# A change to a kernel

A Trainium2 kernel in Tile for eight cores. Each change is traced through the code before it is run; then its result is given, and at the end why.

## The inputs

From the reference program:

~~~python
D_MODEL = 1024
BATCH = 1
SEQ = 1024
DEPTH = 1
N_META = 16
GRID_W = 64
M_HEADS = 4
M_DV = 256
M_DK = 128
M_INNER = M_HEADS * M_DV
M_CONV = 3
M_CHUNK = 64
NA_HEADS = 8
NA_DH = 64
NA_INNER = NA_HEADS * NA_DH
NA_WIN_H_MAX = 8
NA_WIN_W = 16
NA_SEG_W = NA_WIN_W
NA_REGION_W = 2 * NA_WIN_W
N_BRANCH = 2
D_FF = 4 * D_MODEL
EPS = 1e-6
NEG_LOG_GATE = -1e9
OFF_MX = 0
OFF_MO = OFF_MX + M_INNER
OFF_MG = OFF_MO + M_INNER
OFF_Q = OFF_MG + 4 * M_HEADS
OFF_K = OFF_Q + NA_INNER
OFF_V = OFF_K + NA_INNER
OFF_G = OFF_V + NA_INNER
D_IN_PROJ = OFF_G + N_BRANCH * D_MODEL
kernel_name = "hybrid_mlstm_natten_block"
_first_inputs = setup_float32
_narrow_inputs = setup_float32
~~~

The reference program's inputs, by name, type and shape, before any split over the cores:

~~~text
x: bfloat16 [1, 1024, 1024]
meta_tokens: bfloat16 [16, 1024]
norm1_g: bfloat16 [1024]
w_in: bfloat16 [1024, 5648]
mlstm_conv_w: bfloat16 [3, 1, 1024]
mlstm_conv_b: bfloat16 [1024]
mlstm_wq: bfloat16 [4, 256, 128]
mlstm_wk: bfloat16 [4, 256, 128]
mlstm_gate_b: bfloat16 [4, 4]
mlstm_norm_g: bfloat16 [4, 256]
mlstm_skip: bfloat16 [1024]
na_q_norm_g: bfloat16 [64]
na_k_norm_g: bfloat16 [64]
na_rpb: bfloat16 [8, 15, 31]
na_meta_bias: bfloat16 [8, 16]
w_branch_a: bfloat16 [1024, 1024]
w_branch_b: bfloat16 [512, 1024]
w_out: bfloat16 [1024, 1024]
norm2_g: bfloat16 [1024]
w_ff1: bfloat16 [1024, 4096]
w_ff2: bfloat16 [4096, 1024]
~~~

## The kernel

This version passes the check below. Parts that the changes do not touch are left out, as marked.

~~~python
import numpy as np
import ml_dtypes
import concourse.bass as bass
import concourse.tile as tile
from concourse import mybir
from contextlib import ExitStack
BF = mybir.dt.bfloat16
F32 = mybir.dt.float32
ACT = mybir.ActivationFunctionType
ALU = mybir.AluOpType
AX = mybir.AxisListType
NEG = -1.0e30
RG = [list(range(8))]
# ... lines 14 to 45 left out
C_ID, C_TF, C_TB, C_CM, C_FL, C_MP, C_END = 0, 128, 256, 384, 448, 450, 452
def kernel(tc: tile.TileContext, ins: dict, outs: list) -> None:
# ... lines 48 to 50 left out
    jj = pid % 2
# ... lines 52 to 58 left out
    with ExitStack() as es:
        P0 = es.enter_context(tc.sbuf_pool(name="P", bufs=1))
        WP = es.enter_context(tc.sbuf_pool(name="WP", bufs=11))
# ... lines 62 to 64 left out
        ps2 = es.enter_context(tc.psum_pool(name="ps2", bufs=1))
        P = fe.enter_context(tc.sbuf_pool(name="PF", bufs=1))
        T1 = fe.enter_context(tc.sbuf_pool(name="T1", bufs=1))
        T2 = fe.enter_context(tc.sbuf_pool(name="T2", bufs=2))
        def bank(dt=F32):
            return ps1.tile([128, 2048 // (4 if dt == F32 else 2)], dt, name="bk", tag="bk")
        def gbank():
            return psg.tile([128, 512], F32, name="gk", tag="gk")
# ... lines 73 to 78 left out
        identB = cb[:, 0:128]
        revB = cb[:, 128:256]
        big = lambda shape: WP.tile(list(shape), BF, name="wbig", tag="wbig")
# ... lines 82 to 101 left out
        mbB = P.tile([128, 16], BF, name="mbB")
# ... lines 103 to 106 left out
        w_xm, w_o = w_xo[:, 0], w_xo[:, 1]
        nc.sync.dma_start(out=w_xm, in_=w_in[:, :, bass.ds(hh * 256, 256)])
        nc.sync.dma_start(out=tz[:, :], in_=rpad[:])
        ct = P0.tile([128, C_END], F32, name="ct")
        nc.sync.dma_start(out=ct[:], in_=ctab[:, :])
        nc.sync.dma_start(out=w_o, in_=w_in[:, :, bass.ds(hh * 256 + OFF_O, 256)])
        wq = P.tile([128, 2, 128], BF, name="wq")
        wk = P.tile([128, 2, 128], BF, name="wk")
        nc.sync.dma_start(out=wq[:], in_=ins["mlstm_wq"].rearrange("h (c p) d -> p (h c) d", p=128))
        nc.sync.dma_start(out=wk[:], in_=ins["mlstm_wk"].rearrange("h (c p) d -> p (h c) d", p=128))
        B2 = P.tile([128, 14, 64], BF, name="B2")
# ... lines 118 to 133 left out
        onesF = P.tile([128, 128], F32, name="onesF")
# ... lines 135 to 138 left out
        wbv = ins["w_branch_b"].rearrange("(k p) n -> p k n", p=128)
        wov = ins["w_out"].rearrange("(k p) n -> p k n", p=128)
        w1v = ins["w_ff1"].rearrange("(k p) n -> p k n", p=128)
        w2v = ins["w_ff2"].rearrange("(k p) n -> p k n", p=128)
        def wload(pool, src, shape=(128, 8, 512), **kw):
            t = pool.tile(list(shape), BF, **(kw or dict(name="wbig", tag="wbig")))
            nc.sync.dma_start(out=t[:], in_=src)
            return t
        xTt = [big((128, 4, 1024)) for _ in range(2)]
        xTk = lambda k, sl: xTt[k // 4][:, k % 4, sl]
        wg = [wload(WP, w_in[:, :, OFF_G + i * 512:OFF_G + (i + 1) * 512]) for i in range(4)]
        wa = [wload(WP, wav[:, :, i * 512:(i + 1) * 512]) for i in range(2)]
        identF = ct[:, C_ID:C_ID + 128]
# ... lines 152 to 156 left out
        def rsqrt_act(dst, src, scale, bias, pp=128):
# ... lines 158 to 196 left out
        kT = P.tile([64, 1040], BF, name="kT")
        vna = P.tile([128, 8, 64], BF, name="vna")
        vmx = P.tile([16, 64], BF, name="vmx")
        vhalf = P.tile([80, 4, 64], BF, name="vhalf")
        G = P.tile([128, 9, 4], F32, name="G")
# ... lines 202 to 204 left out
        LF = P.tile([128, 64], F32, name="LF")
        LI = P.tile([128, 64], F32, name="LI")
        LP = P.tile([128, 64], F32, name="LP")
# ... lines 208 to 210 left out
        def post_a(pq, nt, pp, ep, nm):
            sq = T2.tile([128, 2, 128], F32, name="sqq")
# ... lines 213 to 223 left out
        def post_b(pq, nt, pp, sv, nm):
            qk = P.tile([128, nt, 128], BF, name=f"qk{nm}", tag="qk" if nt == 1 else f"qk{nm % 2}")
            nc.vector.tensor_tensor(out=qk[0:pp, 0:nt, :].rearrange("p t (g d) -> p t g d", d=64),
                                    in0=pq[0:pp, 0:nt, 0:128].rearrange("p t (g d) -> p t g d", d=64),
                                    in1=sv.rearrange("p (t g) -> p t g", g=2).unsqueeze(3).to_broadcast([pp, nt, 2, 64]), op=ALU.mult)
            return qk
        pqs = {}
        def tm_mm(u):
            pq = gbank()
            pq3 = pq[:, 0:392].rearrange("p (t n) -> p t n", t=2)
            for t in range(2):
                o0 = (2 * u + t) * 128
# ... lines 236 to 247 left out
        def tm_b(u):
            pqs[u] = post_b(pqs[u], 2, 128, svs[u], u)
        def tm_tr(u):
            qk = pqs[u]
            ptk = bank(BF)
            for t in range(2):
                nc.tensor.transpose(ptk[0:64, t * 128:(t + 1) * 128], qk[:, t, 0:64], identB)
                nc.tensor.transpose(ptk[0:64, 256 + t * 128:256 + (t + 1) * 128], qk[:, t, 64:128], identB)
            nc.scalar.activation(qT[:, u * 256:(u + 1) * 256].rearrange("p (b c) -> p b c", c=64)[:, :, ::-1],
                                 ptk[0:64, 0:256].rearrange("p (b c) -> p b c", c=64), ACT.Copy, scale=gqs[:])
            nc.vector.tensor_scalar(kT[:, 16 + u * 256:16 + (u + 1) * 256], ptk[0:64, 256:512], V(21, 64), None, op0=ALU.mult)
# ... lines 259 to 265 left out
        nc.vector.tensor_copy(w_tm[:, :, 192:196], w16[:].rearrange("p k (g h) -> p k g h", h=4)[:, :, :, bass.ds(hh, 1)].rearrange("p k g h -> p k (g h)"))
        tm_mm(0)
        tm_a(0)
        j1 = T2.tile([128, 1024], BF, name="sqa", tag="cva")
# ... lines 270 to 276 left out
        tm_b(0)
# ... lines 278 to 280 left out
        tm_b(1)
        nc.vector.tensor_scalar(xsm[:], xsm[:], rss[:], None, op0=ALU.mult)
        ptv = bank(BF)
        nc.tensor.transpose(ptv[:, 0:22], vrow[:], identB[0:22, 0:22])
        vf = P0.tile([128, 22], F32, name="vf")
        nc.vector.tensor_copy(vf[:], ptv[:, 0:22])
        V = lambda c, p=128: vf[0:p, c:c + 1]
        gqs = P.tile([64, 1], F32, name="gqs")
        nc.vector.tensor_scalar(gqs[:], V(20, 64), 0.125, None, op0=ALU.mult)
        tm_tr(0)
        x_sq(4)
        x_sq(5)
        pts = bank(BF)
        for k in range(8):
            nc.tensor.transpose(pts[:, k * 18:(k + 1) * 18], xsm[:, k * 128:(k + 1) * 128], identB[0:18, 0:18])
        nc.vector.tensor_tensor(out=xsT[:], in0=pts[:, 0:144].rearrange("p (k t) -> p k t", t=18),
# ... lines 297 to 302 stand in the diff
        dgw = P.tile([128, 6, 128], BF, name="dgw")
        for w in range(6):
            nc.vector.tensor_scalar(dgw[:, w, :], identB, V(8 + w), None, op0=ALU.mult)
        tm_mm(3)
        tm_a(2)
        rso = P.tile([128, 4], F32, name="rso")
        nc.vector.tensor_copy(rso[:], rsx[:, bass.ds(jj * 4, 4)])
        rsD = T1.tile([128, 4, 128], F32, name="rsD", tag="cvt")
        nc.vector.tensor_tensor(out=rsD[:], in0=identF.unsqueeze(1).to_broadcast([128, 4, 128]), in1=rso[:].unsqueeze(2).to_broadcast([128, 4, 128]), op=ALU.mult)
        xms = P.tile([128, 2, 21], BF, name="xms")
        xmT = P.tile([128, 2, 514], BF, name="xmT")
        nc.gpsimd.memset(xms[:], 0.0)
        pqm = bank()
        pqm3 = pqm[:, 0:196].rearrange("p (t n) -> p t n", t=1)
        for k in range(8):
            nc.tensor.matmul(pqm[0:16, 0:196], lhsT=xsT[:, k, 0:16], rhs=w_tm[:, k, :], start=(k == 0), stop=(k == 7))
        pvm = bank()
        for k in range(8):
            nc.tensor.matmul(pvm[64:80, 0:64], lhsT=xsT[:, k, 0:16], rhs=w_tm[:, k, 128:192], start=(k == 0), stop=(k == 7))
        pms = bank()
        for c in range(2):
            for k in range(8):
                nc.tensor.matmul(pms[:, c * 18:(c + 1) * 18], lhsT=w_xm[:, k, c * 128:(c + 1) * 128], rhs=xsT[:, k, :], start=(k == 0), stop=(k == 7))
        tm_g(2)
        nc.vector.tensor_copy(G[0:16, 0, :], pqm[0:16, 192:196])
        tm_g(3)
        nc.vector.tensor_tensor(out=G[:], in0=G[:], in1=gbB[:].unsqueeze(1).to_broadcast([128, 9, 4]), op=ALU.add)
        gt = P.tile([128, 9, 2], F32, name="gt")
        gf = G[:].rearrange("p t (d g) -> p t d g", g=2)[:, :, :, 1]
        gi = G[:].rearrange("p t (d g) -> p t d g", g=2)[:, :, :, 0]
# ... lines 333 to 338 stand in the diff
        nc.vector.tensor_copy(xms[:, :, 1:19], pms[:, 0:36].rearrange("p (c t) -> p c t", c=2))
        nc.gpsimd.tensor_copy(xmT[:, :, 0:1], xms[:, :, bass.ds(jj * 2 + 16, 1)])
        nc.gpsimd.tensor_copy(xmT[:, :, 513:514], xms[:, :, bass.ds(jj * 2 + 18, 1)])
        nc.vector.tensor_copy(vhalf[64:80, :, :], pvm[64:80, 0:64].unsqueeze(1).to_broadcast([16, 4, 64]))
        prs = ps2.tile([128, 1024], F32, name="pS", tag="pS")[:, 0:512]
        nc.tensor.matmul(prs, lhsT=onesF[:], rhs=rsD[:].rearrange("p a b -> p (a b)"), start=True, stop=True)
        rsB = P.tile([128, 512], F32, name="rsB")
        nc.scalar.activation(rsB[:], prs, ACT.Copy)
        xq = P0.tile([128, 8, 128], BF, name="xq")
        xqr = P.tile([128, 128], F32, name="xqr")
# ... lines 349 to 366 stand in the diff
        ms_ctx.enter_context(tc.manual_schedule(engines={mybir.EngineType.PE, mybir.EngineType.Activation, mybir.EngineType.DVE}))
        gT = P0.tile([128, 16, 128], BF, name="gT")
        ob = P0.tile([128, 8, 64], BF, name="ob")
        nst = {}
        def na1(u):
            r = 2 * u
            r0 = min(max(r - 4, 0), 8)
            nk = 576 if r in (4, 6, 8, 10) else 512
            n = nk + 16
            pS = ps2.tile([128, 1024], F32, name="pS", tag="pS")
            ql = qT[:, u * 128:(u + 1) * 128]
            nc.tensor.matmul(pS[:, 0:512], lhsT=ql, rhs=kT[:, 16 + r0 * 64:16 + r0 * 64 + 512], start=True, stop=True)
            if nk == 576:
                nc.tensor.matmul(pS[:, 512:576], lhsT=ql, rhs=kT[:, 16 + r0 * 64 + 512:16 + r0 * 64 + 576], start=True, stop=True)
            nc.tensor.matmul(pS[:, nk:n], lhsT=ql, rhs=kT[:, 0:16], start=True, stop=True)
            nst[u] = (pS, r0, nk, n)
        def na1b(u):
            r = 2 * u
            pS, r0, nk, n = nst[u]
            sc = T2.tile([128, 592], F32, name="sc")
            mx = T2.tile([128, 1], F32, name="mx")
            nc.vector.tensor_tensor_reduce(out=sc[:, 0:n], in0=pS[:, 0:n], in1=BT[r][:], scale=1.0, scalar=-3.0e38, op0=ALU.add, op1=ALU.max, accum_out=mx[:])
            nc.vector.tensor_scalar(mx[:], mx[:], -1.0, None, op0=ALU.mult)
            pr = T2.tile([128, 592], BF, name="pr")
            rs = T2.tile([128, 1], F32, name="rs")
            nc.scalar.activation(pr[:, 0:n], sc[:, 0:n], ACT.Exp, bias=mx[:], accum_out=rs[:])
# ... lines 393 to 399 stand in the diff
            m = n - 512
# ... lines 401 to 407 stand in the diff
            po = bank()
            for b in range(4):
                nc.tensor.matmul(po[:, 0:64], lhsT=pTs[:, b * 128:(b + 1) * 128], rhs=vna[:, r0 // 2 + b, :], start=(b == 0), stop=False)
            vl = vhalf[0:m, u - 2, :] if nk == 576 else vmx[:]
# ... lines 412 to 458 stand in the diff
            nc.vector.tensor_tensor(out=t[:], in0=pmt[:], in1=rsB[:], op=ALU.mult)
            nc.scalar.activation(oT[:, c, :], t[:], ACT.Tanh, scale=0.5)
        xo = P.tile([128, 2, 512], BF, name="xo")
        xmm = P.tile([128, 2, 16], BF, name="xmm")
        def conv_mm(src, c, n):
            pc = bank()
            for w in range(3):
                nc.tensor.matmul(pc[:, 0:n], lhsT=dgw[:, 2 * w + c, :], rhs=src[:, c, w:w + n], start=(w == 0), stop=(w == 2))
            a1 = T2.tile([128, 512], F32, name="cva", tag="cva")
            nc.vector.tensor_scalar(a1[:, 0:n], pc[:, 0:n], V(14 + c), None, op0=ALU.add)
            th = T1.tile([128, 512], F32, name="cvt", tag="cvt")
            nc.scalar.activation(th[:, 0:n], a1[:, 0:n], ACT.Tanh, scale=0.5)
# ... lines 471 to 513 stand in the diff
        nc.vector.tensor_copy(bnd[:, 2:3], carB[:, bass.ds(jj * 31 + 5, 1)])
        gsel = P.tile([128, 6], F32, name="gsel")
        nc.vector.tensor_scalar(gsel[:, 0:4], ac[:, bass.ds(jj * 36 + 1, 4)], bnd[:, 2:3], None, op0=ALU.subtract)
# ... lines 517 to 619 stand in the diff
            return psS
        def s_w(i, psS):
            for d in range(2):
                lo, hi = (i * 128, 512) if d == 0 else (0, (i + 1) * 128)
                t = Et[d][:, i, lo:hi]
                nc.vector.tensor_tensor(out=t, in0=psS[:, lo:hi], in1=t, op=ALU.mult)
        hT = P.tile([128, 2, 512], BF, name="hT")
        mst = {}
        def m1(tb):
            tsl = slice(tb * 128, (tb + 1) * 128)
            pns = []
            for d in range(2):
                pn = gbank()
                srcs = range(0, tb + 1) if d == 0 else range(tb, 4)
                for i in srcs:
                    nc.tensor.matmul(pn[:, 0:257], lhsT=Et[d][:, i, tsl], rhs=vv[:, i, :], start=(i == srcs[0]), stop=False)
                nc.tensor.matmul(pn[:, 0:257], lhsT=qw[d][:, tsl], rhs=CC[d][:], start=False, stop=True)
                pns.append(pn)
            mst[tb] = pns
        def m1b(tb):
            pns = mst[tb]
# ... lines 641 to 654 stand in the diff
            nc.gpsimd.tensor_scalar(hss[:], hss[:], 1.0 / 256, 1e-6, op0=ALU.mult, op1=ALU.add)
            powm(hss[:], 1)
            mst[tb] = (h, hss)
        def m2b(tb):
            h, hss = mst[tb]
            hn = T2.tile([128, 256], BF, name="hn")
            nc.vector.tensor_scalar(hn[:], h[:], hss[:], None, op0=ALU.mult)
            mst[tb] = hn
        def m3(tb):
            hn = mst[tb]
            pth = bank(BF)
# ... lines 666 to 755 stand in the diff
        W2 = es.enter_context(tc.sbuf_pool(name="W2", bufs=1, reuse_waits="tile"))
        x_own = W2.tile([128, 1024], BF, name="x_own")
        nc.scalar.dma_start(out=x_own[:], in_=x[bass.ds(pid * 128, 128), :])
        w1 += [wload(WP, w1v[:, :, i * 512:(i + 1) * 512]) for i in range(2, 6)]
        w1 += [wload(W2, w1v[:, :, i * 512:(i + 1) * 512], name=f"w1_{i}") for i in range(6, 8)]
        ya = W2.tile([128, 4, 256], BF, name="ya")
        nc.vector.tensor_copy(ya[:], rA[:].rearrange("p (h j) f -> p h j f", j=2)[:, :, bass.ds(jd, 1), :].rearrange("p h j f -> p h (j f)"))
        mixT = W2.tile([128, 8, 128], BF, name="mixT")
        ta_ = []
        for i in range(2):
            paa = bank()
# ... lines 767 to 770 left out
            nc.vector.scalar_tensor_tensor(out=t[:], in0=gT[:, i * 4:4 + i * 4, :].rearrange("p n t -> p (n t)"), scalar=1.0, in1=paa[:], op0=ALU.add, op1=ALU.mult)
            ta_.append(t)
        pyb = bank()
        for k in range(4):
            nc.tensor.matmul(pyb[:, k * 128:(k + 1) * 128], lhsT=rB[:, 2 * k:2 * k + 2, :].rearrange("p a b -> p (a b)"), rhs=revB, start=True, stop=True)
        ybT = W2.tile([128, 4, 128], BF, name="ybT")
        nc.vector.tensor_copy(ybT[:].rearrange("p a b -> p (a b)"), pyb[:])
        for i in range(2):
            pbb = bank()
            for n in range(4):
                for k in range(4):
                    nc.tensor.matmul(pbb[:, n * 128:(n + 1) * 128], lhsT=wb[:, k, i * 512 + n * 128:i * 512 + (n + 1) * 128], rhs=ybT[:, k, :], start=(k == 0), stop=(k == 3))
            tb_ = T3.tile([128, 512], F32, name="tmpb")
            nc.vector.scalar_tensor_tensor(out=tb_[:], in0=gT[:, 8 + i * 4:12 + i * 4, :].rearrange("p n t -> p (n t)"), scalar=1.0, in1=pbb[:], op0=ALU.add, op1=ALU.mult)
            nc.vector.tensor_tensor(out=mixT[:, i * 4:(i + 1) * 4, :].rearrange("p n t -> p (n t)"), in0=ta_[i][:], in1=tb_[:], op=ALU.add)
        w2 = {}
        w2s = lambda q, s: w2v[:, s * 16:(s + 1) * 16, q * 256:(q + 1) * 256]
        for i, (q, s) in enumerate([(q, s) for q in range(4) for s in range(2)]):
            if i < 5:
                w2[q, s] = wload(W2, w2s(q, s), (128, 16, 256), name=f"w2_{i}")
# ... lines 791 to 797 left out
        for i in range(2):
            sl = slice(i * 512, (i + 1) * 512)
# ... lines 800 to 823 left out
        of = W2.tile([128, 4, 256], BF, name="of")
        with tc.collective(replica_groups=RG, shared_outs=rO, sems=4) as cc:
            incs = []
            for q in range(4):
# ... lines 828 to 831 left out
                inc = cc.remote_dma_broadcast_einops(rO[q], of[:, q, :], remote_sem=cc.sems[q], repeat="R p f -> S p R f")
                cc.wait_inc(cc.sems[q], inc, acquire=[rO[q]])
        for q in range(4):
            nc.scalar.dma_start(out=out[:, q * 256:(q + 1) * 256].rearrange("(r p) f -> p r f", p=128), in_=rO[q])
~~~

## The check

Each version is built for the chip and then run in the instruction-level simulator with its race detector on. The run must end, and the outputs must be finite and agree with the reference within bounds. A version can fail by a data race, a semaphore race, a deadlock, NaN or inf, wrong values, a read of memory that it has not written, or a refusal by the build. The simulator fills memory that was never written with NaN and refuses most reads of bytes that still belong to an earlier tile. Tile gives a tile its slot at its first write; tiles of one tag take their slots in the order in which the code first writes them, while other ready work may be reordered; a deadlock over slots is found when the kernel is built.

## Change 1, to the kernel above

~~~diff
--- before.py
+++ after.py
@@ -297,6 +297,16 @@
                                 in1=g1[:].unsqueeze(2).to_broadcast([128, 8, 18]), op=ALU.mult)
         x_sq(6)
         x_sq(7)
+        cm = ct[:, C_CM:C_CM + 64]
+        BT = {}
+        def bt_make(r, s0, nr):
+            t = P.tile([128, nr * 64 + 16], BF, name=f"bt{r}")
+            nc.gpsimd.tensor_tensor(out=t[:, 0:nr * 64].rearrange("p (a b) -> p a b", b=64), in0=B2[:, s0 - 2:s0 - 2 + nr, :],
+                                    in1=cm.unsqueeze(1).to_broadcast([128, nr, 64]), op=ALU.add)
+            nc.gpsimd.tensor_copy(t[:, nr * 64:], mbB[:])
+            BT[r] = t
+        bt_make(0, 8, 8)
+        bt_make(2, 6, 8)
         x_stats(1)
         tm_mm(2)
         tm_tr(1)
@@ -333,6 +343,12 @@
         nc.scalar.activation(gt[:], gf, ACT.Abs)
         nc.scalar.activation(gt[:], gt[:], ACT.Exp, scale=-1.0)
         nc.scalar.activation(gt[:], gt[:], ACT.Ln, bias=1.0)
+        bt_make(4, 4, 9)
+        nc.gpsimd.memset(BT[4][0:64, 512:576], NEG)
+        nc.gpsimd.memset(BT[4][64:128, 0:64], NEG)
+        for r in (6, 8, 10):
+            BT[r] = BT[4]
+        bt_make(12, 4, 8)
         tm_a(3)
         svm = post_a(pqm3, 1, 16, None, "m")
         tm_b(2)
@@ -349,18 +365,7 @@
         nc.gpsimd.tensor_copy(xqr[:], rsB[:].rearrange("p (a b) -> p a b", b=128)[:, bass.ds(pid % 4, 1), :].rearrange("p a b -> p (a b)"))
         for e in range(2):
             nc.gpsimd.tensor_tensor(out=xq[:, 4 * e:4 * e + 4, :], in0=xTt[e][:, :, bass.ds(pid * 128, 128)], in1=xqr[:].unsqueeze(1).to_broadcast([128, 4, 128]), op=ALU.mult)
-        cm = ct[:, C_CM:C_CM + 64]
-        BT = {}
-        for r, s0, nr in ((0, 8, 8), (2, 6, 8), (4, 4, 9), (12, 4, 8), (14, 2, 8)):
-            t = P.tile([128, nr * 64 + 16], BF, name=f"bt{r}")
-            nc.gpsimd.tensor_tensor(out=t[:, 0:nr * 64].rearrange("p (a b) -> p a b", b=64), in0=B2[:, s0 - 2:s0 - 2 + nr, :],
-                                    in1=cm.unsqueeze(1).to_broadcast([128, nr, 64]), op=ALU.add)
-            nc.gpsimd.tensor_copy(t[:, nr * 64:], mbB[:])
-            BT[r] = t
-        nc.gpsimd.memset(BT[4][0:64, 512:576], NEG)
-        nc.gpsimd.memset(BT[4][64:128, 0:64], NEG)
-        for r in (6, 8, 10):
-            BT[r] = BT[4]
+        bt_make(14, 2, 8)
         for n in range(4):
             nc.gpsimd.tensor_copy(vhalf[0:64, n, :], vna[0:64, 4 + n, :])
         ms_ctx.close()
@@ -393,7 +398,6 @@
             nst[u] = (pr, rs, r0, nk, n)
         def na2(u):
             pr, rs, r0, nk, n = nst[u]
-            nc.vector.reciprocal(rs[:], rs[:])
             pT = bank(BF)
             for b in range(4):
                 nc.tensor.transpose(pT[:, b * 128:(b + 1) * 128], pr[:, b * 128:(b + 1) * 128], identB)
@@ -401,7 +405,8 @@
             nc.tensor.transpose(pT[0:m, 512:640], pr[:, 512:n], identB)
             pTs = T2.tile([128, 640], BF, name="pTs")
             nc.vector.tensor_copy(pTs[:, 0:512], pT[:, 0:512])
-            nc.scalar.activation(pTs[0:m, 512:640], pT[0:m, 512:640], ACT.Copy)
+            nc.vector.tensor_copy(pTs[0:m, 512:640], pT[0:m, 512:640])
+            nc.vector.reciprocal(rs[:], rs[:])
             nst[u] = (pTs, rs, r0, nk, m)
         def na3(u):
             pTs, rs, r0, nk, m = nst[u]
@@ -412,47 +417,15 @@
             nc.tensor.matmul(po[:, 0:64], lhsT=pTs[0:m, 512:640], rhs=vl, start=False, stop=True)
             nc.scalar.activation(ob[:, u, :], po[:, 0:64], ACT.Copy, scale=rs[:])
         def gates(i):
-            pg = ps2.tile([128, 1024], F32, name="pS", tag="pS") if i < 4 else bank()
+            pg = bank()
             for n in range(2):
                 nn = 2 * i + n
                 for k in range(8):
                     nc.tensor.matmul(pg[:, n * 128:(n + 1) * 128], lhsT=wg[nn // 4][:, k, (nn % 4) * 128:(nn % 4 + 1) * 128], rhs=xq[:, k, :], start=(k == 0), stop=(k == 7))
             nc.scalar.activation(gT[:, 2 * i:2 * i + 2, :], pg[:, 0:256].rearrange("p (n t) -> p n t", n=2), ACT.Tanh, scale=0.5)
-        def xm_mm(c):
-            pmt = bank()
-            for k in range(8):
-                nc.tensor.matmul(pmt[:], lhsT=w_xm[:, k, c * 128:(c + 1) * 128], rhs=xTk(k, bass.ds(jj * 512, 512)), start=(k == 0), stop=(k == 7))
-            return pmt
-        pm0 = xm_mm(0)
-        nc.vector.tensor_copy(LI[:].rearrange("p (d t) -> p t d", d=2)[:, 1:9, :], gi[:, 1:9, :])
-        nc.vector.tensor_tensor(out=LI[:, 0:1], in0=gi[:, 0:1, 0], in1=ct[:, C_MP:C_MP + 1], op=ALU.add)
-        nc.vector.scalar_tensor_tensor(out=LF[:].rearrange("p (d t) -> p t d", d=2)[:, 1:9, :], in0=gf[:, 1:9, :], scalar=0.0, in1=gt[:, 1:9, :], op0=ALU.min, op1=ALU.subtract)
-        nc.vector.scalar_tensor_tensor(out=LF[0:16, 0:1], in0=gf[0:16, 0:1, 0], scalar=0.0, in1=gt[0:16, 0:1, 0], op0=ALU.min, op1=ALU.subtract)
-        cs = P.tile([128, 64], F32, name="cs")
-        nc.vector.tensor_tensor_scan(out=LP[:, 1:10], data0=LF[:, 0:9], data1=LF[:, 0:9], initial=0.0, op0=ALU.add, op1=ALU.bypass)
-        nc.vector.tensor_tensor_scan(out=cs[:, 0:9], data0=LF[:, 32:41], data1=LF[:, 32:41], initial=0.0, op0=ALU.add, op1=ALU.bypass)
-        nc.vector.tensor_scalar(LP[:, 32:41], cs[:, 0:9], cs[:, 8:9], -1.0, op0=ALU.subtract, op1=ALU.mult)
-        tm_tr(2)
-        pb = gbank()
-        for d, tri in ((0, C_TF), (1, C_TB)):
-            nc.tensor.matmul(pb[:, d * 32:(d + 1) * 32], lhsT=ct[:, tri:tri + 128], rhs=LF[:, d * 32:(d + 1) * 32], start=True, stop=False)
-            nc.tensor.matmul(pb[:, d * 32:(d + 1) * 32], lhsT=onesF[:], rhs=LP[:, d * 32:(d + 1) * 32], start=False, stop=True)
-        nc.vector.tensor_tensor(out=xmT[:, 0, 1:513], in0=pm0[:], in1=rsB[:], op=ALU.mult)
-        pm1 = xm_mm(1)
-        ac = P.tile([128, 64], F32, name="ac")
-        nc.vector.tensor_tensor(out=ac[:], in0=LI[:], in1=pb[:, 0:64], op=ALU.subtract)
-        bc = P.tile([128, 64], F32, name="bc")
-        nc.scalar.activation(bc[:], pb[:, 0:64], ACT.Copy)
-        tm_b(3)
-        qkm = post_b(pqm3, 1, 16, svm, "m")
-        nc.vector.tensor_copy(vmx[:], pqm[0:16, 128:192])
-        gates(0)
-        nc.vector.tensor_tensor(out=xmT[:, 1, 1:513], in0=pm1[:], in1=rsB[:], op=ALU.mult)
-        def o_mm(c):
-            pmt = bank()
-            for k in range(8):
-                nc.tensor.matmul(pmt[:], lhsT=w_o[:, k, c * 128:(c + 1) * 128], rhs=xTk(k, bass.ds(jj * 512, 512)), start=(k == 0), stop=(k == 7))
-            return pmt
+        def mm8(pmt, w, c, k0, k1):
+            for k in range(k0, k1):
+                nc.tensor.matmul(pmt[:], lhsT=w[:, k, c * 128:(c + 1) * 128], rhs=xTk(k, bass.ds(jj * 512, 512)), start=(k == 0), stop=(k == 7))
         oT = P.tile([128, 2, 512], BF, name="oT")
         def o_post(c, pmt):
             t = T2.tile([128, 512], F32, name="cva", tag="cva")
@@ -471,43 +444,67 @@
             return a1, th
         def conv_fin(dst, c, n, at):
             nc.vector.scalar_tensor_tensor(out=dst[:, c, 0:n], in0=at[1][:, 0:n], scalar=1.0, in1=at[0][:, 0:n], op0=ALU.add, op1=ALU.mult)
+        oh = P.tile([64, 8], F32, name="oh")
+        for d in range(2):
+            nc.gpsimd.tensor_copy(oh[:, d * 4:d * 4 + 4], identF[0:64, bass.ds(jj * 4 + (1 + 32 * d), 4)])
+        flg = P.tile([128, 2], F32, name="flg")
+        nc.gpsimd.tensor_copy(flg[:, 0:1], ct[:, bass.ds(jj + C_FL, 1)])
+        nc.gpsimd.tensor_copy(flg[:, 1:2], ct[:, bass.ds((1 - jj) + C_FL, 1)])
+        vv = P.tile([128, 5, 257], BF, name="vv")
+        nc.gpsimd.memset(vv[:, :, 256:257], 1.0)
+        pm0 = bank()
+        mm8(pm0, w_xm, 0, 0, 8)
+        nc.vector.tensor_copy(LI[:].rearrange("p (d t) -> p t d", d=2)[:, 1:9, :], gi[:, 1:9, :])
+        nc.vector.tensor_tensor(out=LI[:, 0:1], in0=gi[:, 0:1, 0], in1=ct[:, C_MP:C_MP + 1], op=ALU.add)
+        nc.vector.scalar_tensor_tensor(out=LF[:].rearrange("p (d t) -> p t d", d=2)[:, 1:9, :], in0=gf[:, 1:9, :], scalar=0.0, in1=gt[:, 1:9, :], op0=ALU.min, op1=ALU.subtract)
+        nc.vector.scalar_tensor_tensor(out=LF[0:16, 0:1], in0=gf[0:16, 0:1, 0], scalar=0.0, in1=gt[0:16, 0:1, 0], op0=ALU.min, op1=ALU.subtract)
+        cs = P.tile([128, 64], F32, name="cs")
+        nc.vector.tensor_tensor_scan(out=LP[:, 1:10], data0=LF[:, 0:9], data1=LF[:, 0:9], initial=0.0, op0=ALU.add, op1=ALU.bypass)
+        nc.vector.tensor_tensor_scan(out=cs[:, 0:9], data0=LF[:, 32:41], data1=LF[:, 32:41], initial=0.0, op0=ALU.add, op1=ALU.bypass)
+        nc.vector.tensor_scalar(LP[:, 32:41], cs[:, 0:9], cs[:, 8:9], -1.0, op0=ALU.subtract, op1=ALU.mult)
+        po0 = bank()
+        mm8(po0, w_o, 0, 0, 5)
+        pb = gbank()
+        for d, tri in ((0, C_TF), (1, C_TB)):
+            nc.tensor.matmul(pb[:, d * 32:(d + 1) * 32], lhsT=ct[:, tri:tri + 128], rhs=LF[:, d * 32:(d + 1) * 32], start=True, stop=False)
+            nc.tensor.matmul(pb[:, d * 32:(d + 1) * 32], lhsT=onesF[:], rhs=LP[:, d * 32:(d + 1) * 32], start=False, stop=True)
+        nc.vector.tensor_tensor(out=xmT[:, 0, 1:513], in0=pm0[:], in1=rsB[:], op=ALU.mult)
+        ac = P.tile([128, 64], F32, name="ac")
+        nc.vector.tensor_tensor(out=ac[:], in0=LI[:], in1=pb[:, 0:64], op=ALU.subtract)
+        bc = P.tile([128, 64], F32, name="bc")
+        nc.scalar.activation(bc[:], pb[:, 0:64], ACT.Copy)
+        mm8(po0, w_o, 0, 5, 8)
+        ao = P.tile([128, 8], F32, name="ao")
+        for d in range(2):
+            nc.gpsimd.tensor_copy(ao[:, d * 4:d * 4 + 4], ac[:, bass.ds(jj * 4 + (1 + 32 * d), 4)])
         par = gbank()
         nc.tensor.transpose(par[0:64, 0:128], ac[:], identF)
         aR = P.tile([64, 128], F32, name="aR")
         nc.vector.tensor_copy(aR[:], par[0:64, 0:128])
         cmx = P.tile([64, 1], F32, name="cmx")
         nc.vector.tensor_reduce(out=cmx[:], in_=aR[:], axis=AX.X, op=ALU.max)
-        tm_tr(3)
-        ptk = bank(BF)
-        nc.tensor.transpose(ptk[0:64, 0:16], qkm[0:16, 0, 64:128], identB[0:16, 0:16])
-        nc.vector.tensor_scalar(kT[:, 0:16], ptk[0:64, 0:16], V(21, 64), None, op0=ALU.mult)
+        pm1 = bank()
+        mm8(pm1, w_xm, 1, 0, 2)
         pcm = gbank()
         nc.tensor.transpose(pcm[0:1, 0:64], cmx[:], identF[0:64, 0:64])
-        at = conv_mm(xmT, 0, 512)
-        Al = P.tile([64, 128], F32, name="Al")
-        nc.vector.tensor_tensor_scan(out=Al[0:32, :], data0=aR[0:32, :], data1=aR[0:32, :], initial=NEG, op0=ALU.max, op1=ALU.max)
-        nc.vector.tensor_tensor_scan(out=Al[32:64, ::-1], data0=aR[32:64, ::-1], data1=aR[32:64, ::-1], initial=NEG, op0=ALU.max, op1=ALU.max)
         cmr = P.tile([1, 64], F32, name="cmr")
         nc.vector.tensor_copy(cmr[:], pcm[0:1, 0:64])
         nc.vector.tensor_tensor_scan(out=car[:, 1:9], data0=cmr[:, 0:8], data1=cmr[:, 0:8], initial=0.0, op0=ALU.max, op1=ALU.max)
         nc.vector.tensor_tensor_scan(out=car[:, 32:40][:, ::-1], data0=cmr[:, 33:41][:, ::-1], data1=cmr[:, 33:41][:, ::-1], initial=0.0, op0=ALU.max, op1=ALU.max)
-        conv_fin(xo, 0, 512, at)
-        gates(1)
-        at = conv_mm(xmT, 1, 512)
+        tm_tr(2)
+        mm8(pm1, w_xm, 1, 2, 4)
         pcc = gbank()
         nc.tensor.transpose(pcc[0:64, 0:1], car[:], identF[0:1, 0:1])
         nc.tensor.matmul(pcc[:, 64:128], lhsT=onesF[0:1, :], rhs=car[:], start=True, stop=True)
+        Al = P.tile([64, 128], F32, name="Al")
+        nc.vector.tensor_tensor_scan(out=Al[0:32, :], data0=aR[0:32, :], data1=aR[0:32, :], initial=NEG, op0=ALU.max, op1=ALU.max)
+        nc.vector.tensor_tensor_scan(out=Al[32:64, ::-1], data0=aR[32:64, ::-1], data1=aR[32:64, ::-1], initial=NEG, op0=ALU.max, op1=ALU.max)
         carB = P.tile([128, 64], F32, name="carB")
         A = P.tile([64, 128], F32, name="A")
         carc = P.tile([64, 1], F32, name="carc")
         nc.vector.tensor_copy(carc[:], pcc[0:64, 0:1])
         nc.vector.tensor_scalar(A[:], Al[:], carc[:], None, op0=ALU.max)
         nc.vector.tensor_copy(carB[:], pcc[:, 64:128])
-        conv_fin(xo, 1, 512, at)
-        gates(2)
-        flg = P.tile([128, 2], F32, name="flg")
-        nc.gpsimd.tensor_copy(flg[:, 0:1], ct[:, bass.ds(jj + C_FL, 1)])
-        nc.gpsimd.tensor_copy(flg[:, 1:2], ct[:, bass.ds((1 - jj) + C_FL, 1)])
         bnd = P.tile([128, 4], F32, name="bnd")
         nc.gpsimd.tensor_copy(bnd[:, 0:1], carB[:, bass.ds(jj * 4 + 1, 1)])
         nc.gpsimd.tensor_copy(bnd[:, 1:2], carB[:, bass.ds(jj * 4 + 36, 1)])
@@ -517,103 +514,52 @@
         nc.vector.tensor_scalar(gsel[:, 4:5], ac[:, 0:1], bnd[:, 2:3], 0.0, op0=ALU.subtract, op1=ALU.min)
         nc.vector.tensor_scalar(gsel[:, 5:6], ac[:, 0:1], bnd[:, 0:1], 0.0, op0=ALU.subtract, op1=ALU.min)
         nc.scalar.activation(gsel[:], gsel[:], ACT.Exp)
-        at = [conv_mm(xms, c, 16) for c in range(1)]
-        conv_fin(xmm, 0, 16, at[0])
-        at = conv_mm(xms, 1, 16)
-        conv_fin(xmm, 1, 16, at)
+        nc.vector.tensor_tensor(out=gsel[:, 4:5], in0=gsel[:, 4:5], in1=flg[:, 1:2], op=ALU.mult)
+        mm8(pm1, w_xm, 1, 4, 8)
         pac = gbank()
         nc.tensor.transpose(pac[:, 0:64], A[:], identF[0:64, 0:64])
-        nc.vector.tensor_tensor(out=gsel[:, 4:5], in0=gsel[:, 4:5], in1=flg[:, 1:2], op=ALU.mult)
-        vv = P.tile([128, 5, 257], BF, name="vv")
-        nc.gpsimd.memset(vv[:, :, 256:257], 1.0)
-        for i in range(2):
-            pv = bank(BF)
-            for e in range(2):
-                for c in range(2):
-                    o0 = 1 + (2 * i + e) * 128
-                    nc.tensor.transpose(pv[:, e * 256 + c * 128:e * 256 + (c + 1) * 128], xmT[:, c, o0:o0 + 128], identB)
-            nc.scalar.activation(vv[:, 2 * i:2 * i + 2, 0:256], pv[:, 0:512].rearrange("p (e f) -> p e f", e=2), ACT.Copy)
-        pv = bank(BF)
-        for c in range(2):
-            nc.tensor.transpose(pv[0:16, c * 128:(c + 1) * 128], xms[:, c, 1:17], identB)
-        nc.scalar.activation(vv[0:16, 4, 0:256], pv[0:16, 0:256], ACT.Copy)
-        pko = bank()
-        for i in range(4):
-            for c in range(2):
-                nc.tensor.matmul(pko[:, i * 128:(i + 1) * 128], lhsT=xo[:, c, i * 128:(i + 1) * 128], rhs=wk[:, c, :], start=(c == 0), stop=(c == 1))
-        kw = P.tile([128, 6, 128], BF, name="kw")
-        for i in range(4):
-            nc.vector.tensor_scalar(kw[:, i, :], pko[:, i * 128:(i + 1) * 128], gsel[:, i:i + 1], 0.5, op0=ALU.mult, op1=ALU.mult)
-        pkm = bank()
-        for c in range(2):
-            nc.tensor.matmul(pkm[0:16, 0:128], lhsT=xmm[:, c, :], rhs=wk[:, c, :], start=(c == 0), stop=(c == 1))
-        for e in range(2):
-            nc.vector.tensor_scalar(kw[0:16, 4 + e, :], pkm[0:16, 0:128], gsel[0:16, 4 + e:5 + e], 0.5, op0=ALU.mult, op1=ALU.mult)
-        po0 = o_mm(0)
-        pC = bank()
-        for i in range(4):
-            nc.tensor.matmul(pC[:, 0:257], lhsT=kw[:, i, :], rhs=vv[:, i, :], start=(i == 0), stop=False)
-        nc.tensor.matmul(pC[:, 0:257], lhsT=kw[0:16, 4, :], rhs=vv[0:16, 4, :], start=False, stop=True)
-        Cs = P0.tile([128, 257], BF, name="Cs")
-        nc.scalar.activation(Cs[:], pC[:, 0:257], ACT.Copy)
-        rC = P0.tile([128, 8, 257], BF, name="rC")
-        with tc.collective(replica_groups=RG, shared_outs=[rC[:]], sems=1) as cc:
-            (sc_,) = cc.sems
-            ic = cc.remote_dma_broadcast_einops(rC[:], Cs[:], remote_sem=sc_, repeat="R p f -> S p R f")
-            cc.wait_inc(sc_, ic, acquire=[rC[:]])
-        pCm = bank()
-        nc.tensor.matmul(pCm[:, 0:257], lhsT=kw[0:16, 5, :], rhs=vv[0:16, 4, :], start=True, stop=True)
         em_all = P.tile([128, 64], F32, name="em_all")
         nc.vector.tensor_tensor(out=em_all[:], in0=pac[:, 0:64], in1=bc[:], op=ALU.add)
         em = P.tile([128, 8], F32, name="em")
-        ao = P.tile([128, 8], F32, name="ao")
-        oh = P.tile([64, 8], F32, name="oh")
         for d in range(2):
             nc.gpsimd.tensor_copy(em[:, d * 4:d * 4 + 4], em_all[:, bass.ds(jj * 4 + (1 + 32 * d), 4)])
-            nc.gpsimd.tensor_copy(ao[:, d * 4:d * 4 + 4], ac[:, bass.ds(jj * 4 + (1 + 32 * d), 4)])
-            nc.gpsimd.tensor_copy(oh[:, d * 4:d * 4 + 4], identF[0:64, bass.ds(jj * 4 + (1 + 32 * d), 4)])
-        ABt = P.tile([128, 2, 512], F32, name="ABt")
-        QS = 0.5 * (128 ** -0.5)
-        pqq = bank()
-        for c in range(2):
-            nc.tensor.matmul(pqq[:], lhsT=wq[:, c, :], rhs=xo[:, c, :], start=(c == 0), stop=(c == 1))
-        pkk = bank()
-        for c in range(2):
-            nc.tensor.matmul(pkk[:], lhsT=wk[:, c, :], rhs=xo[:, c, :], start=(c == 0), stop=(c == 1))
+        nc.vector.tensor_tensor(out=xmT[:, 1, 1:513], in0=pm1[:], in1=rsB[:], op=ALU.mult)
+        tm_b(3)
+        qkm = post_b(pqm3, 1, 16, svm, "m")
+        nc.vector.tensor_copy(vmx[:], pqm[0:16, 128:192])
+        at0 = conv_mm(xmT, 0, 512)
+        conv_fin(xo, 0, 512, at0)
+        pAs = []
         for d in range(2):
             pA = gbank()
             for i in range(4):
                 nc.tensor.matmul(pA[:, i * 128:(i + 1) * 128], lhsT=oh[:, d * 4 + i:d * 4 + i + 1].to_broadcast([64, 128]), rhs=A[:], start=True, stop=True)
-            nc.vector.tensor_copy(ABt[:, d, :], pA[:])
-        o_post(0, po0)
-        po1 = o_mm(1)
-        o_post(1, po1)
-        nc.scalar.activation(em[:], em[:], ACT.Exp, scale=-1.0)
-        Cm = P.tile([128, 257], F32, name="Cm")
-        nc.vector.tensor_scalar(Cm[:], pCm[:, 0:257], flg[:, 1:2], None, op0=ALU.mult)
-        qt = P.tile([128, 512], BF, name="qt")
-        nc.scalar.activation(qt[:], pqq[:], ACT.Copy, scale=QS)
-        kt = P.tile([128, 512], BF, name="kt")
-        nc.scalar.activation(kt[:], pkk[:], ACT.Copy, scale=0.5)
+            pAs.append(pA)
+        at1 = conv_mm(xmT, 1, 512)
+        conv_fin(xo, 1, 512, at1)
+        tm_tr(3)
+        ptk = bank(BF)
+        nc.tensor.transpose(ptk[0:64, 0:16], qkm[0:16, 0, 64:128], identB[0:16, 0:16])
+        nc.vector.tensor_scalar(kT[:, 0:16], ptk[0:64, 0:16], V(21, 64), None, op0=ALU.mult)
         Et = [P.tile([128, 4, 512], BF, name=f"E{d}") for d in range(2)]
         def e_make(i):
             for d in range(2):
                 lo, hi = (i * 128, 512) if d == 0 else (0, (i + 1) * 128)
                 t = Et[d][:, i, :]
-                nc.scalar.activation(t[:, lo:hi], ABt[:, d, lo:hi], ACT.Exp, scale=-1.0, bias=ao[:, d * 4 + i:d * 4 + i + 1])
+                nc.scalar.activation(t[:, lo:hi], pAs[d][:, lo:hi], ACT.Exp, scale=-1.0, bias=ao[:, d * 4 + i:d * 4 + i + 1])
                 dg = t[:, i * 128:(i + 1) * 128]
                 sg = 1 if d == 0 else -1
                 nc.gpsimd.affine_select(out=dg, in_=dg, pattern=[[sg, 128]], compare_op=ALU.is_ge, fill=0.0, base=0, channel_multiplier=-sg)
-        qw = []
+        qw, wts = [], []
+        def wt_make(d):
+            wt = P.tile([128, 512], BF, name=f"wt{d}")
+            nc.scalar.activation(wt[:], pAs[d][:], ACT.Exp, scale=-1.0, bias=bnd[:, d:d + 1])
+            wts.append(wt)
         def qw_make(d):
-            wt = P.tile([128, 512], BF, name=f"wt{d}")
-            nc.scalar.activation(wt[:], ABt[:, d, :], ACT.Exp, scale=-1.0, bias=bnd[:, d:d + 1])
             t = P.tile([128, 512], BF, name=f"qw{d}")
-            nc.vector.tensor_tensor(out=t[:], in0=qt[:], in1=wt[:], op=ALU.mult)
+            nc.vector.tensor_tensor(out=t[:], in0=qt[:], in1=wts[d][:], op=ALU.mult)
             qw.append(t)
-        wb = wload(WP, wbv[:, :, :], (128, 4, 1024))
-        wo = [wload(WP, wov[:, :, i * 512:(i + 1) * 512]) for i in range(2)]
-        w1 = [wload(WP, w1v[:, :, i * 512:(i + 1) * 512]) for i in range(2)]
+        o_post(0, po0)
         def s_mm(i):
             psS = bank()
             nc.tensor.matmul(psS[:], lhsT=kt[:, i * 128:(i + 1) * 128], rhs=qt[:], start=True, stop=True)
@@ -641,14 +587,13 @@
             h = T2.tile([128, 256], F32, name="hcur")
             dn = T2.tile([128, 2], F32, name="dn")
             for d in range(2):
-                nc.scalar.activation(dn[:, d:d + 1], pns[d][:, 256:257], ACT.Abs)
-            nc.vector.tensor_tensor(out=dn[:], in0=dn[:], in1=em[:].rearrange("p (d t) -> p d t", d=2)[:, :, tb], op=ALU.max)
+                nc.vector.tensor_tensor(out=dn[:, d:d + 1], in0=pns[d][:, 256:257], in1=em[:, d * 4 + tb:d * 4 + tb + 1], op=ALU.abs_max)
             nc.vector.reciprocal(dn[:], dn[:])
             nc.scalar.activation(h[:], pns[0][:, 0:256], ACT.Copy, scale=dn[:, 0:1])
+            mst[tb] = (pns, h, dn)
+        def m1c(tb):
+            pns, h, dn = mst[tb]
             nc.vector.scalar_tensor_tensor(out=h[:], in0=pns[1][:, 0:256], scalar=dn[:, 1:2], in1=h[:], op0=ALU.mult, op1=ALU.add)
-            mst[tb] = h
-        def m2(tb):
-            h = mst[tb]
             hs = T1.tile([128, 256], F32, name="hs")
             hss = T2.tile([128, 1], F32, name="hss")
             nc.scalar.activation(hs[:], h[:], ACT.Square, accum_out=hss[:])
@@ -666,90 +611,177 @@
             for c in range(2):
                 nc.tensor.transpose(pth[:, c * 128:(c + 1) * 128], hn[:, c * 128:(c + 1) * 128], identB)
             nc.scalar.activation(hT[:, :, tb * 128:(tb + 1) * 128], pth[:, 0:256].rearrange("p (c t) -> p c t", c=2), ACT.Copy)
+        ysend = P0.tile([128, 8, 256], BF, name="ysend")
+        ys = ysend[:].rearrange("p (a b) (c t) -> p a b c t", a=2, c=2)
+        gh = P.tile([128, 4], F32, name="gh")
+        zz = [P.tile([128, 512], BF, name=f"z{c}") for c in range(2)]
+        def z_skip():
+            nc.vector.tensor_scalar(gh[:, 0:2], vf[:, 18:20], 0.5, None, op0=ALU.mult)
+            nc.vector.tensor_scalar(gh[:, 2:4], vf[:, 16:18], 0.25, None, op0=ALU.mult)
+            for c in range(2):
+                nc.vector.tensor_scalar(zz[c][:], xo[:, c, :], gh[:, 2 + c:3 + c], None, op0=ALU.mult)
+        def y_out(e):
+            sl = slice(e * 256, (e + 1) * 256)
+            for c in range(2):
+                z = zz[c]
+                nc.vector.scalar_tensor_tensor(out=z[:, sl], in0=hT[:, c, sl], scalar=gh[:, c:c + 1], in1=z[:, sl], op0=ALU.mult, op1=ALU.add)
+                nc.vector.scalar_tensor_tensor(out=ys[:, 0, 2 * e:2 * e + 2, c, :], in0=oT[:, c, sl].rearrange("p (b t) -> p b t", b=2), scalar=1.0,
+                                               in1=z[:, sl].rearrange("p (b t) -> p b t", b=2), op0=ALU.add, op1=ALU.mult)
+                nc.gpsimd.tensor_copy(ys[:, 1, 2 * e:2 * e + 2, c, :], ys[:, 0, 2 * e:2 * e + 2, c, :])
+        wb = wload(WP, wbv[:, :, :], (128, 4, 1024))
+        wo = [wload(WP, wov[:, :, i * 512:(i + 1) * 512]) for i in range(2)]
+        w1 = [wload(WP, w1v[:, :, i * 512:(i + 1) * 512]) for i in range(2)]
+        na1(0)
+        po1 = bank()
+        mm8(po1, w_o, 1, 0, 4)
         e_make(0)
-        gates(3)
-        na1(0)
+        at = conv_mm(xms, 0, 16)
+        conv_fin(xmm, 0, 16, at)
+        at = conv_mm(xms, 1, 16)
+        conv_fin(xmm, 1, 16, at)
+        na1b(0)
+        for i in range(2):
+            pv = bank(BF)
+            for e in range(2):
+                for c in range(2):
+                    o0 = 1 + (2 * i + e) * 128
+                    nc.tensor.transpose(pv[:, e * 256 + c * 128:e * 256 + (c + 1) * 128], xmT[:, c, o0:o0 + 128], identB)
+            nc.scalar.activation(vv[:, 2 * i:2 * i + 2, 0:256], pv[:, 0:512].rearrange("p (e f) -> p e f", e=2), ACT.Copy)
+        pko = bank()
+        for i in range(4):
+            for c in range(2):
+                nc.tensor.matmul(pko[:, i * 128:(i + 1) * 128], lhsT=xo[:, c, i * 128:(i + 1) * 128], rhs=wk[:, c, :], start=(c == 0), stop=(c == 1))
+        kw = P.tile([128, 6, 128], BF, name="kw")
+        for i in range(4):
+            nc.vector.tensor_scalar(kw[:, i, :], pko[:, i * 128:(i + 1) * 128], gsel[:, i:i + 1], 0.5, op0=ALU.mult, op1=ALU.mult)
+        mm8(po1, w_o, 1, 4, 8)
+        o_post(1, po1)
+        na1(1)
+        pv = bank(BF)
+        for c in range(2):
+            nc.tensor.transpose(pv[0:16, c * 128:(c + 1) * 128], xms[:, c, 1:17], identB)
+        nc.scalar.activation(vv[0:16, 4, 0:256], pv[0:16, 0:256], ACT.Copy)
+        pkm = bank()
+        for c in range(2):
+            nc.tensor.matmul(pkm[0:16, 0:128], lhsT=xmm[:, c, :], rhs=wk[:, c, :], start=(c == 0), stop=(c == 1))
+        for e in range(2):
+            nc.vector.tensor_scalar(kw[0:16, 4 + e, :], pkm[0:16, 0:128], gsel[0:16, 4 + e:5 + e], 0.5, op0=ALU.mult, op1=ALU.mult)
+        pC = bank()
+        for i in range(4):
+            nc.tensor.matmul(pC[:, 0:257], lhsT=kw[:, i, :], rhs=vv[:, i, :], start=(i == 0), stop=False)
+        nc.tensor.matmul(pC[:, 0:257], lhsT=kw[0:16, 4, :], rhs=vv[0:16, 4, :], start=False, stop=True)
+        Cs = P0.tile([128, 257], BF, name="Cs")
+        nc.scalar.activation(Cs[:], pC[:, 0:257], ACT.Copy)
+        rC = P0.tile([128, 8, 257], BF, name="rC")
+        with tc.collective(replica_groups=RG, shared_outs=[rC[:]], sems=1) as cc:
+            (sc_,) = cc.sems
+            ic = cc.remote_dma_broadcast_einops(rC[:], Cs[:], remote_sem=sc_, repeat="R p f -> S p R f")
+            cc.wait_inc(sc_, ic, acquire=[rC[:]])
+        na1b(1)
+        na2(0)
+        QS = 0.5 * (128 ** -0.5)
+        pCm = bank()
+        nc.tensor.matmul(pCm[:, 0:257], lhsT=kw[0:16, 5, :], rhs=vv[0:16, 4, :], start=True, stop=True)
+        Cm = P.tile([128, 257], F32, name="Cm")
+        nc.vector.tensor_scalar(Cm[:], pCm[:, 0:257], flg[:, 1:2], None, op0=ALU.mult)
+        pqq = bank()
+        for c in range(2):
+            nc.tensor.matmul(pqq[:], lhsT=wq[:, c, :], rhs=xo[:, c, :], start=(c == 0), stop=(c == 1))
+        qt = P.tile([128, 512], BF, name="qt")
+        nc.scalar.activation(qt[:], pqq[:], ACT.Copy, scale=QS)
+        na1(2)
+        pkk = bank()
+        for c in range(2):
+            nc.tensor.matmul(pkk[:], lhsT=wk[:, c, :], rhs=xo[:, c, :], start=(c == 0), stop=(c == 1))
+        kt = P.tile([128, 512], BF, name="kt")
+        nc.scalar.activation(kt[:], pkk[:], ACT.Copy, scale=0.5)
+        e_make(1)
+        gates(0)
+        na1b(2)
+        na2(1)
+        na3(0)
         b0 = s_mm(0)
-        e_make(1)
-        qw_make(0)
-        na1b(0)
-        b1 = s_mm(1)
-        gates(4)
+        na1(3)
         s_w(0, b0)
         e_make(2)
-        na1(1)
+        gates(1)
+        b1 = s_mm(1)
         s_w(1, b1)
+        na1b(3)
+        na2(2)
+        na3(1)
+        e_make(3)
+        wt_make(0)
+        wt_make(1)
+        na1(4)
         b0 = s_mm(2)
-        e_make(3)
+        gates(2)
+        s_w(2, b0)
+        nc.scalar.activation(em[:], em[:], ACT.Exp, scale=-1.0)
+        b1 = s_mm(3)
+        qw_make(0)
+        na1b(4)
+        na2(3)
+        na3(2)
+        na1(5)
+        gates(3)
+        s_w(3, b1)
         qw_make(1)
-        na2(0)
-        na1b(1)
-        b1 = s_mm(3)
-        gates(5)
-        s_w(2, b0)
-        na1(2)
-        s_w(3, b1)
         Cf = P.tile([128, 257], BF, name="Cf")
         Cb = P.tile([128, 257], BF, name="Cb")
         cin = rC[:, bass.ds(hh * 2 + (1 - jj), 1), :].rearrange("p o f -> p (o f)")
         nc.vector.scalar_tensor_tensor(out=Cf[:], in0=cin, scalar=flg[:, 0:1], in1=Cm[:], op0=ALU.mult, op1=ALU.add)
         nc.vector.tensor_scalar(Cb[:], cin, flg[:, 1:2], None, op0=ALU.mult)
         CC = [Cf, Cb]
-        def period(u, mm=(), fin=(), sq=None, nrm=None, tr=None, g=None):
-            na2(u - 1)
-            na3(u - 2)
-            na1b(u)
-            if u < 7:
-                na1(u + 1)
-            if tr is not None:
-                m3(tr)
-            for tb in fin:
-                m1b(tb)
-            for tb in mm:
-                m1(tb)
-            if sq is not None:
-                m2(sq)
-            if nrm is not None:
-                m2b(nrm)
-            if g is not None:
-                gates(g)
-        period(2, mm=(0,), g=6)
-        period(3, fin=(0,), mm=(1,), sq=0)
-        period(4, fin=(1,), mm=(2,), sq=1, nrm=0)
-        period(5, fin=(2,), mm=(3,), sq=2, nrm=1, tr=0)
-        period(6, fin=(3,), sq=3, nrm=2, tr=1)
+        m1(0)
+        m1b(0)
+        na1b(5)
+        na2(4)
+        m1c(0)
+        na3(3)
+        na1(6)
+        gates(4)
+        m1(1)
+        z_skip()
+        m1b(1)
+        na1b(6)
+        na2(5)
+        m2b(0)
+        m1c(1)
+        na3(4)
+        na1(7)
+        gates(5)
+        m3(0)
+        m1(2)
+        m1b(2)
+        na1b(7)
+        na2(6)
+        m2b(1)
+        m1c(2)
+        na3(5)
+        gates(6)
+        m3(1)
+        m1(3)
+        m1b(3)
+        na2(7)
+        m2b(2)
+        m1c(3)
+        na3(6)
+        y_out(0)
         m3(2)
-        m2b(3)
-        ysend = P0.tile([128, 8, 256], BF, name="ysend")
-        ys = ysend[:].rearrange("p (a b) (c t) -> p a b c t", a=2, c=2)
-        gh = P.tile([128, 4], F32, name="gh")
-        nc.vector.tensor_scalar(gh[:, 0:2], vf[:, 18:20], 0.5, None, op0=ALU.mult)
-        nc.vector.tensor_scalar(gh[:, 2:4], vf[:, 16:18], 0.25, None, op0=ALU.mult)
-        zz = []
-        for c in range(2):
-            z = T2.tile([128, 512], BF, name="z")
-            nc.vector.tensor_scalar(z[:], xo[:, c, :], gh[:, 2 + c:3 + c], None, op0=ALU.mult)
-            zz.append(z)
-        period(7)
-        m3(3)
-        for c in range(2):
-            z = zz[c]
-            nc.vector.scalar_tensor_tensor(out=z[:], in0=hT[:, c, :], scalar=gh[:, c:c + 1], in1=z[:], op0=ALU.mult, op1=ALU.add)
-            nc.vector.scalar_tensor_tensor(out=ys[:, 0, :, c, :], in0=oT[:, c, :].rearrange("p (b t) -> p b t", b=4), scalar=1.0,
-                                           in1=z[:].rearrange("p (b t) -> p b t", b=4), op0=ALU.add, op1=ALU.mult)
-            nc.gpsimd.tensor_copy(ys[:, 1, :, c, :], ys[:, 0, :, c, :])
+        na3(7)
         rA = P0.tile([128, 8, 256], BF, name="rA")
         rB = P0.tile([128, 8, 64], BF, name="rB")
         with tc.collective(replica_groups=RG, shared_outs=[rA[:], rB[:]], sems=2) as cc:
             sa, sb = cc.sems
+            ib = cc.remote_dma_broadcast_einops(rB[:], ob[:], remote_sem=sb, rearrange="R p S t -> S p R t")
+            cc.wait_inc(sb, ib, acquire=[rB[:]])
+            gates(7)
+            m2b(3)
+            m3(3)
+            y_out(1)
             ia = cc.remote_dma_broadcast_einops(rA[:], ysend[:], remote_sem=sa, rearrange="R p S t -> S p R t")
             cc.wait_inc(sa, ia, acquire=[rA[:]])
-            na2(7)
-            na3(6)
-            na3(7)
-            ib = cc.remote_dma_broadcast_einops(rB[:], ob[:], remote_sem=sb, rearrange="R p S t -> S p R t")
-            cc.wait_inc(sb, ib, acquire=[rB[:]])
-        gates(7)
         ms_ctx.close()
         fe.close()
         T3 = es.enter_context(tc.sbuf_pool(name="T3", bufs=2, reuse_waits="tile"))
~~~

### Trace

1. The diff in order.
 - Hunk 1 (297): `cm`, `BT` and `bt_make` move up. `bt_make(0,8,8)` and `bt_make(2,6,8)` run early on GpSimd into `P` tiles `bt0`, `bt2`.
 - Hunk 2 (333): `bt_make(4,4,9)`, two memsets of `BT[4]`, the aliases 6, 8, 10, and `bt_make(12,4,8)`.
 - Hunk 3 (349): the old loop goes; `bt_make(14,2,8)` stays.
 - Hunks 4 and 5 (`na2`): the reciprocal of `rs` moves behind the copies; the tail copy to `pTs` moves from ACT to DVE.
 - Hunk 6 (412): `gates` always uses `bank()`. `mm8` splits a k loop into parts. The gate-sum code is moved.
 - Hunk 7 (471): `oh`, `flg`, `vv`, `ao` move. `pm0`, `po0`, `pm1` are spread. `tm_b(3)`, `qkm` and `vmx` come later.
 - Hunk 8 (517): `ABt` goes; `e_make` and `wt_make` read `pAs` in PSUM.
 - Hunk 9 (`m1b`): `abs_max` on DVE; `m2` becomes `m1c`.
 - Hunk 10 (666): `y_out`, `z_skip`, and a flat order of `na1`, `na1b`, `na2`, `na3`, `m1`, `gates` in place of `period`. The `rB` broadcast moves before `rA`.

2. `bt_make`: are its inputs written, and are the offsets legal? `ct` and `B2` are allocated above, and Tile tracks their writers. `bt_make(4,4,9)` takes `B2[:, 2:11]`, `bt_make(0,8,8)` takes `B2[:, 6:14]`, and B2 has 14 rows. The memsets follow both writes of `bt4`, and the first reader of `BT[4]` is `na1b(2)`. All operands are in SBUF, which GpSimd may use. Closed.

3. PSUM slots of `bk`. The old code kept `po0`, `pCm`, `pqq`, `pkk` live together, so `bk` has at least 4 slots. It also gave `po1` a slot while `pCm`, `pqq`, `pkk` were still live. In the new order, `pqm` stays live to `vmx`. During `tm_tr(2)` the live set is `pqm`, `po0`, `pm1`, `ptk`, which is 4. `pm0` was already released by the `xmT[:, 0, 1:513]` multiply. Four slots suffice.

4. PSUM slots of `gk`. The old `m1` held two, so at least 2 exist. `pqs[3]` now stays live until the late `tm_b(3)`. The other slot serves `pb`, `par`, `pcm`, `pcc`, `pac` in turn. `pb` is freed by `ac` and `bc` before `par`; `par` by `aR`; `pcm` by `cmr`; `pcc` by `carc` and `carB`; each reader precedes the next need. `pAs` then takes both, after `em_all` and `tm_b(3)`. `wt_make(1)` and `e_make(3)` stand before `m1(0)`. `m1(1)` needs `m1c(0)`, which stands earlier. No cycle here.

5. `abs_max`: `em` goes through `ACT.Exp` before `m1b(0)`, so it is positive and the result equals the old Abs followed by max. One input is in PSUM and one in SBUF, which the Trainium skill's PSUM page permits for VectorE. The result and the places of the operands are fine.

6. `pS` has `bufs=1`. `na1(u+1)` always stands after `na1b(u)`: `na1(0)`, `na1b(0)`, `na1(1)`, `na1b(1)`, `na1(2)`, and so on to `na1(7)`, `na1b(7)`. The tile `pr` has two slots: `na1b(2)` needs `pr` of u=0 freed by the transposes of `na2(0)`, which stands before `na1b(2)`. `pTs` of u=2 needs `na3(0)`, which stands before `na2(2)`. These close.

7. `rs` comes from the same pool: `rs = T2.tile([128, 1], F32, name="rs")` with `T2` at `bufs=2`. Does its life end as early as that of `pr`? It is first written by `nc.scalar.activation(pr[:, 0:n], sc[:, 0:n], ACT.Exp, bias=mx[:], accum_out=rs[:])` in `na1b`, inverted in place in `na2`, and last read by `nc.scalar.activation(ob[:, u, :], po[:, 0:64], ACT.Copy, scale=rs[:])` in `na3`. So it lives until `na3(u)`.

8. The old order by hand: `period(u)` called `na2(u - 1)`, `na3(u - 2)`, `na1b(u)`. At u=2 the read of `rs(0)` in `na3(0)` stood before the write of `rs(2)`. Two slots were enough.

9. The new order by hand: `na1b(0)` takes slot 0 and `na1b(1)` takes slot 1. `na2(0)` changes `rs(0)` in place and frees nothing. Then come `na1b(2)`, `na2(1)`, `na3(0)`. The Exp of `na1b(2)` needs a third slot while `rs(0)` and `rs(1)` are both live. Slot 0 is freed only by the ACT Copy of `na3(0)`.

10. Can that Copy run first? Both instructions are on ScalarE, and the section is under `tc.manual_schedule(engines={PE, Activation, DVE})`, whose evident purpose is that these engines keep the written order. The Trainium skill's PSUM page gives the ScalarE queue as strict FIFO. The Exp of u=2 stands first and waits for the slot; the Copy of u=0 stands behind it and is what frees the slot. That is a cycle on one engine, with no dependence on timing.

11. The same order repeats at u=3 (`na1b(3)`, `na2(2)`, `na3(1)`), and at u=7 `na1b(7)` precedes `na3(5)`. Every trip from u=2 on asks for three live `rs`.

12. The remaining `T2` tiles: `hcur` of tb=2 needs `m2b(0)`, which stands earlier; `hss` and `hn` likewise (`m3(0)` before `m2b(2)`). `dn` of tb=2 needs `m1c(0)`, also earlier. `z0` and `z1` in `P` take 2 KiB, as the two slots of `z` did, and `ABt` gives back 4 KiB.

13. In the tail, `ob` is complete after `na3(7)`, before its broadcast. `y_out(0)` covers columns 0 to 255, which `m3(0)` and `m3(1)` filled, and `y_out(1)` follows `m3(3)`. No fault there.

14. Weighing: data flow, banks and operands hold. The one fault found is certain once written order binds ACT: `rs` of u=2 waits for a slot that only a later ACT instruction releases. It is met while the kernel is built, before any value exists. The forecast is a deadlock over the `rs` slots. The remaining doubt is whether the manual section could still move the Copy.

Verdict before the run: it deadlocks (chance of passing: 6 in 100).

### Result

The version deadlocked.

~~~text
concourse.bass_interp.DeadlockException: Deadlock detected!
Tile rs_915 (needed by I-916, InstActivation from kernel.py::397) is waiting for a slot of tag 'rs' (without tag= or offset=, a tile's tag is its name) of pool 'T2' (bufs=2); all of that tag's slots are held by rs_792, rs_858.
Tile wbig_1405 (needed by I-1406, InstDMACopy from kernel.py::145) is waiting for a slot of tag 'wbig' (without tag= or offset=, a tile's tag is its name) of pool 'WP' (bufs=11); all of that tag's slots are held by wbig_1403, wbig_185, wbig_187, wbig_189, wbig_191, wbig_193, wbig_747, wbig_749, wbig_751, wbig_753, wbig_755.
If the tiles on a line above must be live at the same time, raise bufs= for their tag or give some of them another tag.
Core 0, ins I-933, InstActivation from kernel.py::418 deadlocked waiting for instruction I-916, InstActivation from kernel.py::397 to start in instruction I-933
Core 0, ins I-942, InstActivation from kernel.py::549 deadlocked waiting for instruction I-933, InstActivation from kernel.py::418 to start in instruction I-942
Core 0, ins I-943, InstTensorScalarAffineSelect from kernel.py::552 deadlocked waiting for instruction I-942, InstActivation from kernel.py::549 to complete in instruction I-943
Core 0, ins I-944, InstActivation from kernel.py::549 deadlocked waiting for instruction I-942, InstActivation from kernel.py::549 to start in instruction I-944
Core 0, ins I-945, InstTensorScalarAffineSelect from kernel.py::552 deadlocked waiting for instruction I-944, InstActivation from kernel.py::549 to complete in instruction I-945
Core 0, ins I-963, InstActivation from kernel.py::425 deadlocked waiting for instruction I-944, InstActivation from kernel.py::549 to start in instruction I-963
Core 0, ins I-974, InstActivation from kernel.py::397 deadlocked waiting for instruction I-916, InstActivation from kernel.py::397 to start in instruction I-974
[cut]
~~~

## Why change 1 failed

Another version passed the same check. Against the failing version:

~~~diff
--- before.py
+++ after.py
@@ -393,7 +393,7 @@
             nc.vector.tensor_tensor_reduce(out=sc[:, 0:n], in0=pS[:, 0:n], in1=BT[r][:], scale=1.0, scalar=-3.0e38, op0=ALU.add, op1=ALU.max, accum_out=mx[:])
             nc.vector.tensor_scalar(mx[:], mx[:], -1.0, None, op0=ALU.mult)
             pr = T2.tile([128, 592], BF, name="pr")
-            rs = T2.tile([128, 1], F32, name="rs")
+            rs = P.tile([128, 1], F32, name=f"rs{u}")
             nc.scalar.activation(pr[:, 0:n], sc[:, 0:n], ACT.Exp, bias=mx[:], accum_out=rs[:])
             nst[u] = (pr, rs, r0, nk, n)
         def na2(u):
@@ -587,7 +587,8 @@
             h = T2.tile([128, 256], F32, name="hcur")
             dn = T2.tile([128, 2], F32, name="dn")
             for d in range(2):
-                nc.vector.tensor_tensor(out=dn[:, d:d + 1], in0=pns[d][:, 256:257], in1=em[:, d * 4 + tb:d * 4 + tb + 1], op=ALU.abs_max)
+                nc.scalar.activation(dn[:, d:d + 1], pns[d][:, 256:257], ACT.Abs)
+            nc.vector.tensor_tensor(out=dn[:], in0=dn[:], in1=em[:].rearrange("p (d t) -> p d t", d=2)[:, :, tb], op=ALU.max)
             nc.vector.reciprocal(dn[:], dn[:])
             nc.scalar.activation(h[:], pns[0][:, 0:256], ACT.Copy, scale=dn[:, 0:1])
             mst[tb] = (pns, h, dn)
~~~

`rs = T2.tile([128, 1], F32, name="rs")` has two slots. `rs` of trip u is written by the Exp in `na1b(u)` and last read by the Copy with `scale=rs[:]` in `na3(u)`. Change 1 orders the calls `na1b(0)`, `na1b(1)`, `na2(0)`, `na1b(2)`, `na2(1)`, `na3(0)`, so at the third Exp two `rs` are live and a third is wanted.

The message agrees: `rs_915`, needed by I-916, waits while `rs_792` and `rs_858` hold the tag; by the code order these are u=2, 0 and 1. I-933, the Copy of `na3(0)` (the only `na3` Copy written between the Exps of u=2 and u=3, I-916 and I-974), waits for I-916 to start on the same engine. The slot is freed only by an instruction behind the one that waits.

The deciding rule, a tag's slots and the kept ACT order, comes from the code (`bufs=2`, `tc.manual_schedule`) and the message. The `wbig` line is likely a consequence: its tiles are freed by later work.

The same tile passed before because `period(u)` ran `na3(u - 2)` before `na1b(u)`.

The repair's `rs = P.tile([128, 1], F32, name=f"rs{u}")` gives each of the eight trips its own tag, so no slot is awaited. This cures it. The repair's other hunk puts `ACT.Abs` and the max back in `m1b`; it touches no `rs` and frees none of its slots. The build stops while the instructions are being ordered, so no program exists and nothing reaches a chip.

The trace in hindsight. The forecast was right, and by the real cause. Steps 7 to 10 decided it: the life of `rs` up to `na3(u)`, two slots, and the Exp of u=2 placed before the Copy of u=0. Recounted, step 11 holds too: from u=2 to u=7 each `na1b(u)` stands before `na3(u - 2)`. Step 5 on `abs_max` stays untested: the build stopped first, and the version that passed no longer has that line.

Step 10 took the fixed ACT order from an "evident purpose", which was a guess; the message settles it, since I-933 waits for I-916 to start. That also answers the doubt that closes step 14. The waiting `wbig` tile was not examined in any step. Step 3 inferred the bank count from the old order because the pool line is left out.

To carry over. When calls are reordered under a manual schedule, count for each tile tag, the small statistics included, how many are live from first write to last read, and compare with `bufs`. If a write finds all of its tag's slots held, and each is freed only by an instruction behind that write on the same ordered engine, it is a deadlock.
